# A change to a kernel

A Trainium2 kernel in raw Bass. Each change is traced through the code before it is run; then its result is given, and at the end why.

## The inputs

From the reference program:

~~~python
D_MODEL = 1024
BATCH = 1
SEQ = 512
DEPTH = 1
HEAD_DIM = 64
N_HEADS = 8
N_KV_HEADS = 2
GROUP = N_HEADS // N_KV_HEADS
WINDOW = 128
BLOCK = 128
ATTN_SCALE = HEAD_DIM ** -0.5
ATTN_WIDTH = N_HEADS * HEAD_DIM
KV_WIDTH = N_KV_HEADS * HEAD_DIM
CONV_GROUPS = 8
CONV_WIDTH = CONV_GROUPS * 64
CONV_K = 3
IN_WIDTH = ATTN_WIDTH + 2 * KV_WIDTH + 3 * CONV_WIDTH + 2 * D_MODEL
D_FF = 2816
FFN_CONV_K = 3
NORM_EPS = 1e-5
DEPTH_2 = 2
CHUNK = 64
MIX_WIDTH = D_MODEL
ATT_HEADS = 8
ATT_HEAD_DIM = 64
ATT_WIDTH = ATT_HEADS * ATT_HEAD_DIM
LEFT_CHUNKS = 8
BAND = (LEFT_CHUNKS + 1) * CHUNK
REL_CLIP = 256
RET_HEADS = 4
RET_HEAD_DIM = 128
RET_WIDTH = RET_HEADS * RET_HEAD_DIM
SPLIT_WIDTHS = (ATT_WIDTH, ATT_WIDTH, ATT_WIDTH, ATT_WIDTH,
                RET_WIDTH, RET_WIDTH, RET_WIDTH, RET_WIDTH)
IN_WIDTH_2 = sum(SPLIT_WIDTHS)
EPS = 1e-6
ROPE_BASE = 10000.0
NEG_INF = -1e30
_drawn_inputs = setup_inputs
def setup_inputs(seed=0):
    out = dict(first_inputs(seed))
    for name, value in second_inputs(seed + 1).items():
        if name != "x":
            out[name + "_2"] = value
    return out
def setup_inputs(seed=0):
    import zlib
    import numpy as np
    out = dict(_drawn_inputs(seed))
    spreads = {}
    factors = {'sinks': 7.599, 'ffn_norm': 2.922, 'rel_bias_2': 8.0, 'final_gain_2': 2.867}
    for name, (base, spread) in spreads.items():
        noise = np.random.default_rng([zlib.crc32(name.encode()), seed]).standard_normal(out[name].shape)
        drawn = base * np.exp(spread * noise) if base else spread * noise
        out[name] = __import__('jax').numpy.asarray(drawn.astype(out[name].dtype))
    for name, factor in factors.items():
        out[name] = (out[name] * factor).astype(out[name].dtype)
    return out
~~~

## The kernel

This version passes the check below. Parts that the changes do not touch are left out, as marked.

~~~python
from contextlib import ExitStack
import numpy as np
import concourse.bass as bass
from concourse import mybir
ACT = mybir.ActivationFunctionType
ALU = mybir.AluOpType
F32 = mybir.dt.float32
F32R = mybir.dt.float32r
I32 = mybir.dt.int32
AX = mybir.AxisListType
MASKED = -1e30
ROUND = float(1.5 * 2 ** 23)
WH, WL, Z = 0, 3072, 6144
XH, XL = Z, Z + 4096
QA, QB, K1A, K1B, K2, VV = Z + 8192, Z + 10240, Z + 12288, Z + 12800, Z + 13312, Z + 13824
P1H, P1L = Z + 14848, Z + 15872
MH, ML = Z + 8192, Z + 12288
AH, AL, CH, CL = Z + 16896, Z + 18944, Z + 20992, Z + 23040
GH, GL = Z + 8192, Z + 16384
AV, RVH, RVL = Z + 8192, Z + 12288, Z + 14336
YRH, YRL = AV, AV + 2048
QK = Z + 16384
P2H, P2L = Z + 21504, Z + 23168
YAH, YAL = Z + 24832, Z + 26880
R_COLS = Z + 28928
RAW, H = 0, 3072
ID = 7168
PV = 7296
PV_BIN, PV_CW, PV_FC, PV_G1, PV_G2, PV_GF, PV_GN, PV_SINK, PV_INV = 0, 34, 46, 178, 186, 194, 202, 218, 226
PV_COLS = 227
SMALL = PV + PV_COLS
COS, SIN = 7680, 8192
RB, ACC, T0 = 8704, 9216, 9728
Y = 11264
F_COLS = Y + 6760
XIN, JUNK = Y, Y + 4096
MASK, S1, P1, VF, CC, U1, CV = (Y, Y + 256, Y + 1280, Y + 3328, Y + 3840, Y + 4352, Y + 4864)
TA, TC = S1, S1 + 1024
CG, CVV, TH, TR = Y, Y + 1024, Y + 2048, Y + 2560
SB, PB, DT, HK, SG, OB, RO = (Y, Y + 1280, Y + 2560, Y + 3584, Y + 4608, Y + 5632, Y + 6144)
PARTS = [list(range(0, 8)), list(range(8, 16)), list(range(16, 22))]
RET_SLOTS = ((17, 18), (19, 20), (21, 22), (23, 24))
SLOTS = ["q1", "k1", "g0", "g1", "q2", "k2", "v4", "v5", "g2", "q3", "k3", "g3", "q4", "k4", "v6",
         "v7", "q5", "k5", "g4", "q6", "k6", "q7", "k7", "g5", "g6", "g7"]
def tall(w, c0, nk=8, k0=0):
    return [(w, [(128 * (k0 + k), 128)], c0, 128) for k in range(nk)]
def wide(w, ks, cols):
    return [(w, [(128 * k, 128)], c, 128) for k in ks for c in cols]
def qcols(ks, ts):
    out = []
    for k in ks:
        for t in ts:
            out.append(("w_in", [(128 * k, 128)], 64 * t, 64))
            out.append(("w_in", [(128 * k, 128)], 64 * (4 + t), 64))
    return out
def attn_rows(c0):
    return [("w_attn_branch", [(64 * t, 64), (64 * (4 + t), 64)], c0, 128) for t in range(4)]
def item_col(i, what):
    if i < 4:
        return {"q": 0, "k": 512, "g": 1536}[what] + 128 * i
    return {"q": 2048, "k": 2560, "g": 3584}[what] + 128 * (i - 4)
# ... lines 62 to 112 left out
class Queues:
    def __init__(self):
        self.q = {e: [] for e in ("sync", "scalar", "vector", "gpsimd", "tensor")}
        self.count = {}
        self.at = {}
    def put(self, engine, name, after, fn, sem=None, step=1):
        if name is not None:
            sem = sem or engine
            self.count[sem] = self.count.get(sem, 0) + step
            assert name not in self.at, name
            self.at[name] = (sem, self.count[sem])
        for w in after:
            assert w in self.at, (name, w)
        self.q[engine].append((name, [self.at[w] for w in after], fn, sem, step))
    def A(self, name, after, fn):
        self.put("scalar", name, after, fn)
    def V(self, name, after, fn):
        self.put("vector", name, after, fn)
    def G(self, name, after, fn):
        self.put("gpsimd", name, after, fn)
    def T(self, name, after, fn):
        self.put("tensor", name, after, fn)
    def dma(self, name, after, out, src, sem, engine="sync"):
        self.put(engine, name, after, lambda e: e.dma_start(out, src), sem=sem, step=16)
    def emit(self, engine, e, sems):
        waited = {}
        for name, waits, fn, sem, step in self.q[engine]:
            for s, v in waits:
                if waited.get(s, 0) < v:
                    e.wait_ge(sems[s], v)
                    waited[s] = v
            inst = fn(e)
            if name is not None:
                inst.then_inc(sems[sem], step)
def two_blocks_kernel(nc, w_units, consts, dmat, x, pvec, positions, rel, gain, out, stop=None):
    units = plan()
    keys = [k for k, _ in units]
    widths = [sum(b[3] for b in blocks) for _, blocks in units]
    index = {k: i for i, k in enumerate(keys)}
    NU = len(keys)
    ctx = ExitStack()
    with ctx:
        RA = ctx.enter_context(nc.sbuf_tensor("RA", [128, R_COLS], F32R))
        FA = ctx.enter_context(nc.sbuf_tensor("FA", [128, F_COLS], F32))
        PS = [ctx.enter_context(nc.psum_tensor(f"ps{i}", [128, 512], F32)) for i in range(8)]
        Q = Queues()
        A, V, G, T, dma = Q.A, Q.V, Q.G, Q.T, Q.dma
        def R(c, n=512, p0=0, p1=128):
            return RA[p0:p1, c:c + n]
        def Rf(c, n=512, p0=0, p1=128):
            return RA[p0:p1, c:c + n].bitcast(F32)
        def F(c, n=512, p0=0, p1=128):
            return FA[p0:p1, c:c + n]
        def steps(ap, dims):
            return bass.AP(ap.tensor, ap.offset, [list(ap.ap[0])] + dims)
        def bank(b, n=512, c=0, p0=0, p1=128):
            return PS[b][p0:p1, c:c + n]
        small_next = [SMALL]
        def columns(n):
            c = small_next[0]
            small_next[0] += n
            assert small_next[0] <= COS
            return c
        def copy(dst, src):
            return lambda eng: eng.activation(dst, src, ACT.Copy)
        def func(dst, src, f, scale=1.0, bias=0.0, accum=None):
            if accum is None:
                return lambda eng: eng.activation(dst, src, f, bias=bias, scale=scale)
            return lambda eng: eng.activation(dst, src, f, bias=bias, scale=scale, accum_out=accum)
        def tt(dst, a, b, op):
            return lambda eng: eng.tensor_tensor(dst, a, b, op)
        def sub(dst, a, b):
            return tt(dst, a, b, ALU.subtract)
        def mul(dst, a, b):
            return tt(dst, a, b, ALU.mult)
        def add(dst, a, b):
            return tt(dst, a, b, ALU.add)
        def stt(dst, a, s, b, op0, op1):
            return lambda eng: eng.scalar_tensor_tensor(dst, a, s, b, op0=op0, op1=op1)
        def ts(dst, src, s1, op0, s2=None, op1=None):
            if s2 is None:
                return lambda e: e.tensor_scalar(dst, src, s1, None, op0=op0)
            return lambda e: e.tensor_scalar(dst, src, s1, s2, op0=op0, op1=op1)
        def recip(dst, src):
            return lambda e: e.reciprocal(dst, src)
        def mmul(dst, a, b, start, stop_):
            return lambda e: e.matmul(dst, a, b, start=start, stop=stop_)
        freed, held = {}, set()
        def take(x):
            assert x not in held, x
            held.add(x)
            return freed.pop(x, [])
        def free(x, *names):
            held.discard(x)
            freed[x] = list(names)
        def in_step(chains):
            chains = [c for c in chains if c is not None]
            while chains:
                chains = [c for c in chains if next(c, 0) is None]
        def staggered(chains):
            chains = list(chains)
            for n in range(len(chains) + 1):
                if n < len(chains):
                    next(chains[n], 0)
                if n:
                    in_step([chains[n - 1]])
        later = []
        def catch_up(n):
            in_step([later.pop(0)() for _ in range(min(n, len(later)))])
        midway = []
        def at_half():
            jobs = midway[:]
            del midway[:]
            for job in jobs:
                job()
        issued = [0]
        prepared = [0]
        w_slot = {u: (WH + 1024 * (u % 3), WL + 1024 * (u % 3)) for u in range(NU)}
        f3 = index["f3"]
        for n in range(4):
            w_slot[f3 + n] = (XH + 2048 * n, XH + 2048 * n + 1024)
        w_slot[f3 + 4] = (QK, QK + 1024)
        def load_to(u):
            while issued[0] <= min(u, NU - 1):
                v = issued[0]
                n = widths[v]
                dma(f"raw.{v}", [f"wl.{v - 3}"] if v >= 3 else ["x.3"], F(RAW + 1024 * (v % 3), n),
                    w_units[v][:, 0:n], f"raw{v % 3}")
                issued[0] += 1
        def prepare_to(u):
            while prepared[0] <= min(u, NU - 1):
                v = prepared[0]
                load_to(v)
                n = widths[v]
                h, l = w_slot[v]
                wait = [f"raw.{v}"]
                if 3 <= v < f3:
                    wait.append(f"gemm.{keys[v - 3]}")
                if v == f3:
                    wait.append("gemm.1g7")
                if v == f3 + 4:
                    wait.append("1s.10.1")
                A(f"wh.{v}", wait, copy(R(h, n), F(RAW + 1024 * (v % 3), n)))
                V(f"wl.{v}", [f"wh.{v}"], sub(R(l, n), F(RAW + 1024 * (v % 3), n), Rf(h, n)))
                prepared[0] += 1
                load_to(v + 3)
        def unit(key):
            u = index[key]
            prepare_to(u + 2)
            return u
        def mm3(o, sh, sl, mh, ml, start, stop_, after=(), name=None):
            T(None, after, mmul(o, sh, mh, start, False))
            T(None, [], mmul(o, sh, ml, False, False))
            T(name, [], mmul(o, sl, mh, False, stop_))
        def gemm_tall(key, b, xh, xl, nk=8, xafter=None):
            u = unit(key)
            h, l = w_slot[u]
            for k in range(nk):
                after = [f"wl.{u}"] + take(f"bank{b}") if k == 0 else []
                if xafter is not None:
                    after = after + xafter(k)
                mm3(bank(b), R(h + 128 * k, 128), R(l + 128 * k, 128), R(xh(k)), R(xl(k)),
                    k == 0, k == nk - 1, after, f"gemm.{key}" if k == nk - 1 else None)
                if k == nk // 2 - 1:
                    at_half()
        def gemm_pair(keys_, banks, xh, xl, nk=8, xafter=None):
            us = [unit(keys_[0]), index[keys_[1]]]
            for k in range(nk):
                for key, u, b in zip(keys_, us, banks):
                    h, l = w_slot[u]
                    after = [f"wl.{u}"] + take(f"bank{b}") if k == 0 else []
                    if xafter is not None:
                        after = after + xafter(k)
                    mm3(bank(b), R(h + 128 * k, 128), R(l + 128 * k, 128), R(xh(k)), R(xl(k)),
                        k == 0, k == nk - 1, after, f"gemm.{key}" if k == nk - 1 else None)
                at_half()
        def gemm_wide(key, ks, banks, xh, xl, first, last, xafter):
            u = unit(key)
            h, l = w_slot[u]
            for i, k in enumerate(ks):
                for m, b in enumerate(banks):
                    after = xafter(k)
                    if i == 0 and m == 0:
                        after = after + [f"wl.{u}"]
                    if first and i == 0:
                        after = after + take(f"bank{b}")
                    c = 512 * i + 128 * m
                    fin = i == 1 and m == len(banks) - 1
                    mm3(bank(b), R(h + c, 128), R(l + c, 128), R(xh(k)), R(xl(k)),
                        first and i == 0, last and i == 1, after, f"gemm.{key}" if fin else None)
                if i == 0:
                    at_half()
        def token_major(key, ks, places, colw, first, last, xafter=None):
# ... lines 306 to 329 left out
        def next_bank(banks):
            b = banks[ring[0] % len(banks)]
            ring[0] += 1
            return b
        tr = [0]
        def t_slot():
            s = tr[0] % 3
            tr[0] += 1
            return T0 + 512 * s, f"t{s}"
        def turn_squares(tag, src, b, after):
            for t in range(4):
                T(f"{tag}.sT" if t == 3 else None, after + ["ident"] + take(f"bank{b}") if t == 0 else [],
                  lambda e, t=t: e.transpose(bank(b, 128, 128 * t), F(src + 128 * t, 128), F(ID, 128)))
        def sum_squares(tag, b, dst):
            V(f"{tag}.ss", [f"{tag}.sT"], lambda e: e.tensor_reduce(
                F(dst, 4), bank(b).rearrange("p (t f) -> p t f", t=4), AX.X, ALU.add))
            free(f"bank{b}", f"{tag}.ss")
        def col_rstd(tag, ms, dst, tmp, after, n=4):
            A(f"{tag}.s", after, func(F(tmp, n), F(ms, n), ACT.Sqrt))
            V(f"{tag}.r", [f"{tag}.s"], recip(F(dst, n), F(tmp, n)))
            V(f"{tag}.t", [f"{tag}.r"], mul(F(tmp, n), F(ms, n), F(dst, n)))
            V(f"{tag}.u", [f"{tag}.t"], stt(F(tmp, n), F(tmp, n), -0.5, F(dst, n), ALU.mult, ALU.mult))
            V(tag, [f"{tag}.u"], stt(F(dst, n), F(tmp, n), 1.5, F(dst, n), ALU.add, ALU.mult))
        def bit_rstd(tag, ss, ms, dst, tmp, after, scale, eps, E=G):
            if ss is not None:
                E(f"{tag}.m", after, ts(F(ms, 4), F(ss, 4), scale, ALU.mult, eps, ALU.add))
                after = [f"{tag}.m"]
            y, t = F(dst, 4), F(tmp, 4)
            E(f"{tag}.b", after, lambda e: e.tensor_copy(t, F(ms, 4).bitcast(I32)))
            E(f"{tag}.c", [f"{tag}.b"], ts(t, t, -0.5, ALU.mult, float(0x5F3759DF), ALU.add))
            E(f"{tag}.d", [f"{tag}.c"], lambda e: e.tensor_copy(y.bitcast(I32), t))
            prev = f"{tag}.d"
            for n in range(3):
                last = tag if n == 2 else f"{tag}.y{n}"
                E(f"{tag}.t{n}", [prev], mul(t, F(ms, 4), y))
                if E is V:
                    V(f"{tag}.u{n}", [f"{tag}.t{n}"], stt(t, t, -0.5, y, ALU.mult, ALU.mult))
                    V(last, [f"{tag}.u{n}"], stt(y, t, 1.5, y, ALU.add, ALU.mult))
                else:
                    G(f"{tag}.u{n}", [f"{tag}.t{n}"], mul(t, t, y))
                    G(f"{tag}.v{n}", [f"{tag}.u{n}"], ts(t, t, -0.5, ALU.mult, 1.5, ALU.add))
                    G(last, [f"{tag}.v{n}"], mul(y, t, y))
                prev = last
        def spread(tag, col, b, after):
            for t in range(4):
                T(tag if t == 3 else None, after + ["ident"] + take(f"bank{b}") if t == 0 else [],
                  lambda e, t=t: e.transpose(bank(b, 128, 128 * t), F(col + t, 1).to_broadcast([128, 128]),
                                             F(ID, 128)))
        def finish():
            with nc.Block() as block:
                sems = {s: ctx.enter_context(nc.semaphore(f"s_{s}")) for s in Q.count}
                @block.sync
                def _(e):
                    Q.emit("sync", e, sems)
                    for s in sorted(Q.count):
                        if s.startswith("out") or stop:
                            e.wait_ge(sems[s], Q.count[s])
                @block.scalar
                def _(e):
                    Q.emit("scalar", e, sems)
                @block.vector
                def _(e):
                    Q.emit("vector", e, sems)
                @block.gpsimd
                def _(e):
                    Q.emit("gpsimd", e, sems)
                @block.tensor
                def _(e):
                    Q.emit("tensor", e, sems)
        dma("ident", [], F(ID, 128), consts[0], "c0")
        for t in range(4):
            dma(f"x.{t}", [], F(XIN + 1024 * t, 1024), x[0, 128 * t:128 * t + 128, :], f"x{t}")
            if t == 1:
                dma("pvec", [], F(PV, PV_COLS), pvec, "c1")
        dma("raw.0", ["x.1"], F(RAW, widths[0]), w_units[0], "raw0")
        issued[0] = 1
        HB, NSINK, SS, MS, RC, TMP = columns(16), columns(8), columns(4), columns(4), columns(4), columns(4)
        V("one", [], lambda e: e.memset(F(TMP, 4), 1.0))
        A("table", ["one"], func(F(RC, 4), F(TMP, 4), ACT.Sqrt))
        V("nsink", ["pvec"], ts(F(NSINK, 8), F(PV + PV_SINK, 8), -1.0, ALU.mult))
        V("hb", ["pvec"], ts(F(HB, 16), F(PV + PV_BIN + 18, 16), 0.5, ALU.mult))
        for t in range(4):
            A(f"ss.{t}", [f"x.{t}"] + ([f"ss.{t - 1}"] if t else []), func(
                F(JUNK, 1024), F(XIN + 1024 * t, 1024), ACT.Square, accum=F(SS + t, 1)))
            for half in range(2):
                b = 2 * t + half
                for k in range(4):
                    c = XIN + 1024 * t + 512 * half + 128 * k
                    T(f"xT.{b}" if k == 3 else None,
                      [f"x.{t}", "ident"] + take(f"bank{b}") if k == 0 else [],
                      lambda e, c=c, b=b, k=k: e.transpose(bank(b, 128, 128 * k), F(c, 128), F(ID, 128)))
                dst = steps(F(H + 2048 * half + 128 * t, 128), [[512, 4], [1, 128]])
                src = bank(b).rearrange("p (k t) -> p k t", k=4)
                if b == 6:
                    V("ms", ["ss.3"], ts(F(MS, 4), F(SS, 4), 1.0 / 1024, ALU.mult, 1e-5, ALU.add))
                    col_rstd("rc", MS, RC, TMP, ["ms"])
                if b < 7:
                    V(f"h0.{b}", [f"xT.{b}"], lambda e, d=dst, s=src: e.tensor_copy(d, s))
                else:
                    A(f"h0.{b}", [f"xT.{b}"], copy(dst, src))
                free(f"bank{b}", f"h0.{b}")
        prepare_to(0)
        spread("rb", RC, 0, ["rc"])
        def first_operand(k):
            t, tn = t_slot()
            V(f"xn.{k}", ["rb", "h0.7", "h0.6", "pvec"] + take(tn),
              stt(F(t), F(H + 512 * k), F(PV + PV_G1 + k, 1), bank(0), ALU.mult, ALU.mult))
            A(f"xh.{k}", [f"xn.{k}"], copy(R(XH + 512 * k), F(t)))
            yield
            (G if k % 2 else V)(f"xl.{k}", [f"xh.{k}"], sub(R(XL + 512 * k), F(t), Rf(XH + 512 * k)))
            free(tn, f"xl.{k}")
            if k in (1, 3):
                prepare_to(k // 2 + 1)
        staggered(first_operand(k) for k in range(8))
        free("bank0", "xn.7")
        if stop == "p0":
            return finish()
        xh = lambda k: XH + 512 * k
        xl = lambda k: XL + 512 * k
        def stacked_q(key, b, qa, qb, after, bias=None, scale=1.0):
            for n, (q, p) in enumerate(((qa, 0), (qb, 64))):
                src = bank(b, 512, 0, p, p + 64)
                f = ACT.Copy if bias is None else ACT.Identity
                bb = 0.0 if bias is None else F(bias, 1, p, p + 64)
                A(f"{key}.h{n}", after, func(R(q, 512, p, p + 64), src, f, scale=scale, bias=bb))
            yield
            for n, (q, p) in enumerate(((qa, 0), (qb, 64))):
                src = bank(b, 512, 0, p, p + 64)
                dst, hi = R(q, 512, 64 - p, 128 - p), Rf(q, 512, p, p + 64)
                if bias is None:
                    fn = stt(dst, src, scale, hi, ALU.mult, ALU.subtract)
                else:
                    fn = stt(dst, src, F(bias, 1, p, p + 64), hi, ALU.add, ALU.subtract)
                V(f"{key}.l{n}", [f"{key}.h1"], fn)
            free(f"bank{b}", f"{key}.l1")
        def stacked_k(key, b, k1a, k1b, k2, after, bias=None):
            n = 0
            for k1, p in ((k1a, 0), (k1b, 64)):
                for d in (p, 64 - p):
                    src = bank(b, 512, 0, p, p + 64)
                    f = ACT.Copy if bias is None else ACT.Identity
                    bb = 0.0 if bias is None else F(bias, 1, p, p + 64)
                    A(f"{key}.h{n}", after, func(R(k1, 512, d, d + 64), src, f, bias=bb))
                    n += 1
            yield
            for n, (k1, p) in enumerate(((k1a, 0), (k1b, 64))):
                src = bank(b, 512, 0, p, p + 64)
                dst, hi = R(k2, 512, p, p + 64), Rf(k1, 512, p, p + 64)
                if bias is None:
                    fn = sub(dst, src, hi)
                else:
                    fn = stt(dst, src, F(bias, 1, p, p + 64), hi, ALU.add, ALU.subtract)
                V(f"{key}.l{n}", [f"{key}.h3"], fn)
            free(f"bank{b}", f"{key}.l1")
        def stacked_scores(o, q, k1, k2, head, i, k0, nk, after, name):
            p = 64 * head
            T(None, after, mmul(o, R(q + 128 * i, 128), R(k1 + k0, nk), True, False))
            T(name, [], mmul(o, R(q + 128 * i, 128, p, p + 64), R(k2 + k0, nk, p, p + 64), False, True))
        def stacked_v(key, b, dst, after):
            src = bank(b).rearrange("p (h d) -> p h d", h=8)
            d = lambda c: steps(R(dst + c, 64), [[128, 8], [1, 64]])
            return src, d(0), d(64)
        qb = [1, 2, 3, 4]
        bin_ = PV + PV_BIN
        for g in range(4):
            gemm_wide(f"q.w{g}", [2 * g, 2 * g + 1], qb, xh, xl, g == 0, g == 3, lambda k: [f"xl.{k}"])
        dma("mask", ["ss.3", "xT.7"], F(MASK, 256), consts[1:3].rearrange("a p q -> p a q"), "c2")
        gemm_tall("k", 5, xh, xl)
        staggered(stacked_q(f"q{m}", qb[m], QA + 512 * m, QB + 512 * m, ["gemm.q.w3"], bin_ + m) for m in range(4))
        gemm_tall("v", 6, xh, xl)
        in_step([stacked_k("k", 5, K1A, K1B, K2, ["gemm.k"], bin_ + 4)])
        A("vf", ["gemm.v"], func(F(VF), bank(6), ACT.Identity, bias=F(bin_ + 5, 1)))
        free("bank6", "vf")
        stages = [(n, g) for n in range(4) for g in range(2)]
        DEN, ND, RD, SE = columns(8), columns(8), columns(8), columns(8)
        small = lambda base, s, n=4: F(base + 4 * (s % 2), n)
        def a_scores(s):
            n, g = stages[s]
            k0 = 128 * max(n - 1, 0)
            nk = 128 * (n + 1) - k0
            for t in range(4):
                b = 4 + t // 2
                after = take(f"bank{b}") if t % 2 == 0 else []
                if s == 0:
                    after = after + ["k.l1", "q3.l1"]
                stacked_scores(bank(b, nk, 256 * (t % 2)), (QA, QB)[g] + 512 * t, (K1A, K1B)[g], K2, g, n,
                               k0, nk, after, f"S.{s}.{t}")
        def a_softmax(s):
# ... lines 518 to 542 left out
        def a_transpose(s):
            n, g = stages[s]
            pb = P1 + 1024 * (s % 2)
            for j in range(2 if n else 1):
                b = 6 + j
                for t in range(4):
                    after = [f"pn.{s}.3"] + take(f"bank{b}") if t == 0 else []
                    T(f"pT.{s}.{j}" if t == 3 else None, after, lambda e, t=t, j=j, b=b: e.transpose(
                        bank(b, 128, 128 * t), F(pb + 256 * t + 128 * j, 128), F(ID, 128)))
            for t in range(4):
                free(f"p1.{s % 2}.{t}", f"pT.{s}.{1 if n else 0}")
        def a_split(s):
            n, g = stages[s]
            blocks = range(2 if n else 1)
            for j in blocks:
                A(f"pTh.{s}.{j}", [f"pT.{s}.{j}"] + take(f"pt1.{j}"), copy(R(P1H + 512 * j), bank(6 + j)))
            yield
            for j in blocks:
                V(f"pTl.{s}.{j}", [f"pTh.{s}.{j}"], sub(R(P1L + 512 * j), bank(6 + j), Rf(P1H + 512 * j)))
                free(f"bank{6 + j}", f"pTl.{s}.{j}")
# ... lines 563 to 575 left out
        def both_halves(tag, after, head, dst):
            p, o = 64 * head, 64 - 64 * head
            A(f"{tag}.o", after, func(F(dst, 512, p, p + 64), bank(3, 512, 0, o, o + 64), ACT.Copy))
            yield
            V(tag, [f"{tag}.o"], add(F(dst, 512, p, p + 64), F(dst, 512, p, p + 64), bank(3, 512, 0, p, p + 64)))
            free("bank3", tag)
        def a_finish(s):
            n, g = stages[s]
            p0, p1 = 64 * g, 64 * g + 64
            t, tn = t_slot()
            yield from both_halves(f"as.{s}", [f"at.{s}"] + take(tn), g, t)
            d = lambda c: steps(R(c + 128 * n, 128, p0, p1), [[512, 4], [1, 128]])
            src = F(t, 512, p0, p1).rearrange("p (t q) -> p t q", t=4)
            A(f"ah.{s}", [f"as.{s}"], copy(d(AH), src))
            yield
            V(f"al.{s}", [f"ah.{s}"], sub(d(AL), src, d(AH).bitcast(F32)))
            free(tn, f"al.{s}")
# ... lines 593 to 697 left out
        if stop == "merged":
            return finish()
        def squares(tag, m, after, acc, engine=V):
            if m == 0:
                A(f"{tag}q.0", after + take(tag), func(F(acc), F(H), ACT.Square))
                return
            t, tn = t_slot()
            A(f"{tag}q.{m}", after + take(tn), func(F(t), F(H + 512 * m), ACT.Square))
            engine(f"{tag}a.{m}", [f"{tag}q.{m}", f"{tag}q.0"] + ([f"{tag}a.{m - 1}"] if m > 1 else []),
                   add(F(acc), F(acc), F(t)))
            free(tn, f"{tag}a.{m}")
        def residual(done, b, m, gain_col, tag, xread):
            V(f"{tag}h.{m}", [done], stt(F(H + 512 * m), bank(b), 0.5, F(H + 512 * m), ALU.mult, ALU.add))
            free(f"bank{b}", f"{tag}h.{m}")
            squares(tag, m, [f"{tag}h.{m}"], ACC, G)
            gain = F(PV + gain_col + m, 1)
            A(f"{tag}g.{m}", [f"{tag}h.{m}", xread], func(R(xh(m)), F(H + 512 * m), ACT.Copy, scale=gain))
            yield
            V(f"{tag}l.{m}", [f"{tag}g.{m}"], stt(R(xl(m)), F(H + 512 * m), gain, Rf(xh(m)), ALU.mult, ALU.subtract))
        def normalise(tag, k, gain_col, read):
            t, tn = t_slot()
            V(f"{tag}.f{k}", take(tn), stt(F(t), F(H + 512 * k), F(gain_col + k, 1), F(RB), ALU.mult, ALU.mult))
            A(f"{tag}.h{k}", [f"{tag}.f{k}", read], copy(R(xh(k)), F(t)))
            yield
            V(f"{tag}.l{k}", [f"{tag}.h{k}"], sub(R(xl(k)), F(t), Rf(xh(k))))
            free(tn, f"{tag}.l{k}")
        mh = lambda k: MH + 512 * k
        ml = lambda k: ML + 512 * k
        def project(tag, banks, xh, xl, nk, xafter, job):
            gemm_pair([f"{tag}0", f"{tag}1"], banks[:2], xh, xl, nk, xafter)
            later.append(lambda: job(0, banks[0]))
            later.append(lambda: job(1, banks[1]))
            for m in range(2, 8):
                gemm_tall(f"{tag}{m}", banks[m], xh, xl, nk)
                later.append(lambda m=m: job(m, banks[m]))
                catch_up(2)
        project("o", [next_bank(B8) for _ in range(8)], mh, ml, 8, lambda k: [f"ml.{k}"],
                lambda m, b: residual(f"gemm.o{m}", b, m, PV_G2, "n2", "gemm.gc7"))
        if stop == "wout":
            return finish()
        act_of = lambda j: j if j < 16 else j - 16
        def ffn_half(j, w, b, done, first=False):
            cb = (CG, CVV)[w] + 512 * (j % 2)
            nm = "gv"[w]
            tap = lambda i: F(PV + PV_FC + 3 * (j + 22 * w) + i, 1)
            u = lambda n: bank(b, n)
            tn = None
# ... lines 745 to 768 left out
        def half_job(j, w, b, done, first=False):
            yield from ffn_half(j, w, b, done, first)
            if w:
                yield from ffn_act(j)
        ub = [next_bank(B8) for _ in range(4)]
        sb_, rb_ = next_bank(B8), next_bank(B8)
        raw_x = lambda k: [f"n2l.{k}"]
        for g in range(4):
            gemm_wide(f"u.w{g}", [2 * g, 2 * g + 1], ub, xh, xl, g == 0, g == 3, raw_x)
            if g == 0:
                turn_squares("n2", ACC, sb_, ["n2a.7"])
                free("n2", "n2.sT")
                sum_squares("n2", sb_, SS)
                bit_rstd("n2.rc", SS, MS, RC, TMP, ["n2.ss"], 1.0 / 1024, 1e-5, V)
            if g == 1:
                spread("n2.rb", RC, rb_, ["n2.rc"])
                A("rn2", ["n2.rb"], copy(F(RB), bank(rb_)))
                free(f"bank{rb_}", "rn2")
            if g >= 2:
                staggered(normalise("x2", k, PV + PV_G2, f"gemm.u.w{k // 2}") for k in range(4 * g - 8, 4 * g - 4))
        for j in range(2):
            for w in range(2):
                later.append(lambda j=j, w=w: half_job(j, w, ub[2 * j + w], "gemm.u.w3", True))
        def up_pair(j):
            for w, nm in ((0, "ug"), (1, "uv")):
                b = next_bank(B8)
                gemm_tall(f"{nm}{j}", b, xh, xl, 8, (lambda k: [f"x2.l{k}"]) if j == 2 else None)
                later.append(lambda b=b, w=w, nm=nm: half_job(j, w, b, f"gemm.{nm}{j}"))
                catch_up(2 if w == 0 and j % 2 == 0 and len(later) > 1 else 1)
        posw, t_a, t_b, t_c, t_d, t_e = (TR + 512 * i for i in range(6))
        dma("pos", ["mc.7"], F(posw).bitcast(I32), positions.rearrange("(o n) -> o n", o=1).to_broadcast([128, 512]), "c3")
        G("tr.p", ["pos"], lambda e: e.tensor_copy(F(t_a), F(posw).bitcast(I32)))
        gi = [0]
        def g_step(fn):
            prev = f"tr.{gi[0]}" if gi[0] else "tr.p"
            gi[0] += 1
            G(f"tr.{gi[0]}", [prev], fn)
        ang, hi_, lo_, acc, prod, whole = F(t_a), F(t_b), F(t_c), F(t_d), F(t_e), F(posw)
        g_step(ts(ang, ang, F(PV + PV_INV, 1), ALU.mult))
# ... lines 808 to 827 left out
        TWO_PI = 6.2831845
        def trig():
            A("cos", [trig_ready], func(F(COS), prod, ACT.Sin, scale=TWO_PI))
            A("sin.a", [trig_ready], func(F(SIN, 512, 0, 64), F(t_d, 512, 0, 64), ACT.Sin, scale=TWO_PI))
            A("sin", ["sin.a"], func(F(SIN, 512, 64, 128), F(t_d, 512, 64, 128), ACT.Sin, scale=-TWO_PI))
        gh = lambda j: GH + 512 * act_of(j)
        gl = lambda j: GL + 512 * act_of(j)
        def down(part, m, b):
            V(f"d{part}h.{m}", [f"gemm.d{part}.{m}"], stt(F(H + 512 * m), bank(b), 0.5, F(H + 512 * m), ALU.mult, ALU.add))
            free(f"bank{b}", f"d{part}h.{m}")
# ... lines 838 to 885 left out
        for l in range(2):
# ... lines 887 to 890 left out
            for g in range(4):
                token_major(f"{l}v{g}", [2 * g, 2 * g + 1], [(t, 0) for t in range(4)], 512,
                            g == 0, g == 3, xready)
                if g == 0 and l == 0:
# ... lines 895 to 899 left out
                    V("f1.ms", ["f1.ss"], ts(F(MS, 4), F(SS, 4), 1.0 / 1024, ALU.mult, 1e-5, ALU.add))
                    V("f2.a", ["f2.ss"], ts(F(MS2, 4), F(SS2, 4), 1.0 / 1024, ALU.mult))
                    V("f2.b", ["f1.ms"], ts(F(RC2, 4), F(MS, 4), eps, ALU.mult))
                    V("f2.ms", ["f2.a", "f2.b"], add(F(MS2, 4), F(MS2, 4), F(RC2, 4)))
                    bit_rstd("0rcol", None, MS2, R12, TMP, ["f2.ms"], None, None, V)
                    bit_rstd("f1.rc", None, MS, RC, TMP2, ["f1.ms"], None, None)
                if g == 0 and l == 1:
                    turn_squares("n3", ACC, 4, ["n3a.7"])
                    free("n3", "n3.sT")
                    free("acc", "n3.sT")
                    sum_squares("n3", 4, SS)
                    bit_rstd("1rcol", SS, MS, RC, TMP, ["n3.ss"], 1.0 / 1024, eps, V)
                if g == 1:
                    spread(f"{pre}rb", rcol, 4, [f"{pre}rcol"])
                    A(f"{pre}rn", [f"{pre}rb"], copy(F(RB), bank(4)))
                    free("bank4", f"{pre}rn")
                if g == 2 and l == 0:
                    spread("r1b", RC, 5, ["f1.rc"])
                if g >= 2:
                    staggered(normalise(f"{pre}x", k, gcol, f"gemm.{l}v{k // 2}") for k in range(4 * g - 8, 4 * g - 4))
                    if g == 2 and l == 0:
                        A("r1", ["r1b"], copy(F(OB), bank(5)))
                        free("bank5", "r1")
                    for k in range(4 * g - 8, 4 * g - 4):
                        if l == 0:
                            hk = F(H + 512 * k)
                            G(f"z.{k}", [f"f1q.{k}", f"0x.f{k}"], ts(hk, hk, F(PV + PV_GF + k, 1), ALU.mult))
                            G(f"x1.{k}", ["r1", f"z.{k}"], mul(hk, hk, F(OB)))
            if l == 0:
                free("ob", "x1.7")
            normed = lambda k: [f"{pre}x.l{k}"]
            gemm_tall(f"{l}q0", 6, xh, xl, 8, normed)
            for t in range(4):
                src, dh, dl = stacked_v("av", t, AV + 1024 * t, [])
                rc = F(rcol + t, 1)
                A(f"{pre}avh.{t}", [f"gemm.{l}v3", f"{pre}rcol"], func(dh, src, ACT.Copy, scale=rc))
                V(f"{pre}avl.{t}", [f"{pre}avh.{t}"], stt(dl, src, rc, dh.bitcast(F32), ALU.mult, ALU.subtract))
                free(f"bank{t}", f"{pre}avl.{t}")
            def item_cols(i):
                base = QK + 2560 * (i % 2)
                return [base + 512 * n for n in range(5)]
# ... lines 941 to 964 left out
            def evac_gate(i, b, key):
                t, tn = t_slot()
                A(f"{key}.t", [f"gemm.{key}"] + take(tn), func(F(t), bank(b), ACT.Tanh, scale=0.5))
                yield
                V(f"{pre}gt.{i}", [f"{key}.t"] + take(f"sg{i % 2}"), stt(
                    F(SG + 512 * (i % 2)), F(t), 1.0, bank(b), ALU.add, ALU.mult))
                free(f"bank{b}", f"{pre}gt.{i}")
                free(tn, f"{pre}gt.{i}")
            def load_head(h):
                if h < 8:
                    src = bass.AP(rel.tensor, rel.offset + (l * 8 + h) * 768 + 129, [[1, 128], [1, 512]])
                    dma(f"{pre}hk.{h}", take(f"hk{h % 2}") + ["sin"], F(HK + 512 * (h % 2)), src, f"hk{h % 2}")
                else:
                    dma(f"{pre}D.{h}", take(f"dt{h % 2}") + ["sin"], F(DT + 512 * (h % 2)), dmat[h - 8], f"dt{h % 2}")
# ... lines 979 to 1037 left out
            def half_turn(h, half):
                for n, i in enumerate(((3, 0), (2, 1))[half]):
                    if h >= 8:
                        continue
                    b = 6 + n
                    for j in range(i + 1):
                        after = [f"{pre}pn.{h}.{i}"] + take(f"bank{b}") if j == 0 else []
                        T(f"{pre}pT.{h}.{i}" if j == i else None, after, lambda e, i=i, j=j, b=b: e.transpose(
                            bank(b, 128, 128 * j), F(PB + hoff[i] + 128 * j, 128), F(ID, 128)))
                    free(f"pb{i}", f"{pre}pT.{h}.{i}")
# ... lines 1048 to 1094 left out
                        def split():
                            A(f"{pre}yh.{p}", [f"{pre}yg.{p}"], copy(R(YAH + 512 * p), F(t)))
                            G(f"{pre}yl.{p}", [f"{pre}yh.{p}"], sub(R(YAL + 512 * p), F(t), Rf(YAH + 512 * p)))
                            free(tn, f"{pre}yl.{p}")
# ... lines 1099 to 1104 left out
                def statistics():
                    turn_squares(f"{pre}n{h}", RO, 7, [f"{pre}oq.{h}"])
                    free("ro", f"{pre}n{h}.sT")
                    sum_squares(f"{pre}n{h}", 7, SS)
                    bit_rstd(f"{pre}n{h}", SS, MS, RC, TMP, [f"{pre}n{h}.ss"], 1.0 / 128, eps, V)
                    if l == 1 and h == 11:
                        midway.append(lambda: midway.append(scale_and_gate))
                    else:
                        midway.append(scale_and_gate)
# ... lines 1114 to 1121 left out
                    def split():
                        A(f"{pre}yh.{i}", [f"{pre}yg.{i}", f"{pre}o.7"], copy(R(YRH + 512 * n), F(t)))
                        V(f"{pre}yl.{i}", [f"{pre}yh.{i}"], sub(R(YRL + 512 * n), F(t), Rf(YRH + 512 * n)))
                        free(tn, f"{pre}yl.{i}")
# ... lines 1126 to 1191 left out
                    def evacuate(name=name, i=i, b=b, key=key):
                        yield from evac_gate(i, b, key) if name[0] == "g" else evac_qk(i, name[0], b, key)
# ... lines 1194 to 1249 left out
            FS = columns(12)
            FG = RAW
            def f_piece(t, n, half, c0, w, done):
                c = xtm[t] + 512 * half + c0
                b = fb[t][half] if c0 == 0 else fb[0][0]
                V(f"fx.{t}.{n}", [done, f"xm.{t}.{half}"], stt(
                    F(c, w), bank(b, w), 0.5, F(c, w), ALU.mult, ALU.add))
                free(f"bank{b}", f"fx.{t}.{n}")
                q, qn = t_slot()
                A(f"fq.{t}.{n}", [f"fx.{t}.{n}"] + take(qn), func(
                    F(q, w), F(c, w), ACT.Square, accum=F(FS + 3 * t + n, 1)))
                free(qn, f"fq.{t}.{n}")
# ... lines 1262 to 1315 left out
    ident = np.eye(128, dtype=np.float32)
# ... lines 1317 to 1332 left out
    src = {"w_in": a["w_in"][0], "w_attn_branch": a["w_attn_branch"][0], "w_conv_branch": a["w_conv_branch"][0],
           "w_out": a["w_out"][0], "w_up": a["w_up"][0], "w_down": a["w_down"][0]}
# ... lines 1335 to 1347 left out
    consts, dm, inv = host_constants()
# ... lines 1349 to 1367 left out
def kernel(**inputs):
    import concourse.bacc as _bacc
    from concourse.bass_utils import run_bass_kernel_spmd as _run
    arrays = lay_out(inputs)
    nc = _bacc.Bacc("TRN2", target_bir_lowering=False, num_devices=1)
    args = [nc.dram_tensor(n, v.shape, mybir.dt.from_np(v.dtype), kind="ExternalInput").ap()
            for n, v in arrays.items()]
    args.append(nc.dram_tensor("out0", (1, 512, 1024), F32, kind="ExternalOutput").ap())
    two_blocks_kernel(nc, *args)
    r = _run(nc, [arrays], core_ids=[0])
    return r.results[0]["out0"]
~~~

## The check

Each version is built for the chip and then run in the instruction-level simulator with its race detector on. The run must end, and the outputs must be finite and agree with the reference within bounds. A version can fail by a data race, a semaphore race, a deadlock, NaN or inf, wrong values, a read of memory that it has not written, or a refusal by the build. The simulator fills memory that was never written with NaN and refuses most reads of bytes that still belong to an earlier tile.

## Change 1, to the kernel above

~~~diff
--- before.py
+++ after.py
@@ -236,7 +236,7 @@
             while issued[0] <= min(u, NU - 1):
                 v = issued[0]
                 n = widths[v]
-                dma(f"raw.{v}", [f"wl.{v - 3}"] if v >= 3 else ["x.3"], F(RAW + 1024 * (v % 3), n),
+                dma(f"raw.{v}", [f"wl.{v - 3}"] if v >= 3 else [], F(RAW + 1024 * (v % 3), n),
                     w_units[v][:, 0:n], f"raw{v % 3}")
                 issued[0] += 1
         def prepare_to(u):
@@ -397,71 +397,68 @@
                 def _(e):
                     Q.emit("tensor", e, sems)
         dma("ident", [], F(ID, 128), consts[0], "c0")
-        for t in range(4):
-            dma(f"x.{t}", [], F(XIN + 1024 * t, 1024), x[0, 128 * t:128 * t + 128, :], f"x{t}")
-            if t == 1:
-                dma("pvec", [], F(PV, PV_COLS), pvec, "c1")
-        dma("raw.0", ["x.1"], F(RAW, widths[0]), w_units[0], "raw0")
-        issued[0] = 1
+        x_cols = x[0].rearrange("(t p) c -> p t c", t=4)
+        def load_x(j):
+            dma(f"x.{j}", [], steps(F(XIN + 256 * j, 256), [[1024, 4], [1, 256]]),
+                x_cols[:, :, 256 * j:256 * j + 256], f"x{j}")
+        load_x(0)
+        dma("pvec", [], F(PV, PV_COLS), pvec, "c1")
+        load_to(0)
+        load_x(1)
+        load_to(1)
+        load_x(2)
+        load_x(3)
+        load_to(2)
         HB, NSINK, SS, MS, RC, TMP = columns(16), columns(8), columns(4), columns(4), columns(4), columns(4)
+        SQ = columns(8)
         V("one", [], lambda e: e.memset(F(TMP, 4), 1.0))
-        A("table", ["one"], func(F(RC, 4), F(TMP, 4), ACT.Sqrt))
+        A("table", ["one"], func(F(RC, 4), F(TMP, 4), ACT.Exp))
+        xh = lambda k: XH + 512 * k
+        xl = lambda k: XL + 512 * k
+        xt_bank = lambda k: (0, 5, 6, 7)[k % 4]
+        def turn_x(k):
+            for t in range(4):
+                b = xt_bank(k)
+                T(f"xT.{k}" if t == 3 else None, [f"x.{k // 2}", "ident"] + take(f"bank{b}") if t == 0 else [],
+                  lambda e, t=t, b=b: e.transpose(bank(b, 128, 128 * t), F(XIN + 1024 * t + 128 * k, 128), F(ID, 128)))
+        def first_operand(k):
+            b, gain = xt_bank(k), F(PV + PV_G1 + k, 1)
+            A(f"xh.{k}", [f"xT.{k}", "pvec"], func(R(xh(k)), bank(b), ACT.Copy, scale=gain))
+            yield
+            V(f"xl.{k}", [f"xh.{k}"], stt(R(xl(k)), bank(b), gain, Rf(xh(k)), ALU.mult, ALU.subtract))
+        def keep_x(k):
+            b = xt_bank(k)
+            A(f"h0.{k}", [f"xT.{k}"], copy(F(H + 512 * k), bank(b)))
+            free(f"bank{b}", f"xl.{k}", f"h0.{k}")
+        def square_x(half):
+            for t in range(4):
+                A(f"ss.{half}.{t}", [f"x.{2 * half}", f"x.{2 * half + 1}"] , func(
+                    F(JUNK, 512), F(XIN + 1024 * t + 512 * half, 512), ACT.Square, accum=F(SQ + 4 * half + t, 1)))
+        for k in range(4):
+            turn_x(k)
+        staggered(first_operand(k) for k in range(2))
+        prepare_to(0)
+        staggered(first_operand(k) for k in range(2, 4))
+        for k in range(4):
+            keep_x(k)
+        square_x(0)
         V("nsink", ["pvec"], ts(F(NSINK, 8), F(PV + PV_SINK, 8), -1.0, ALU.mult))
         V("hb", ["pvec"], ts(F(HB, 16), F(PV + PV_BIN + 18, 16), 0.5, ALU.mult))
-        for t in range(4):
-            A(f"ss.{t}", [f"x.{t}"] + ([f"ss.{t - 1}"] if t else []), func(
-                F(JUNK, 1024), F(XIN + 1024 * t, 1024), ACT.Square, accum=F(SS + t, 1)))
-            for half in range(2):
-                b = 2 * t + half
-                for k in range(4):
-                    c = XIN + 1024 * t + 512 * half + 128 * k
-                    T(f"xT.{b}" if k == 3 else None,
-                      [f"x.{t}", "ident"] + take(f"bank{b}") if k == 0 else [],
-                      lambda e, c=c, b=b, k=k: e.transpose(bank(b, 128, 128 * k), F(c, 128), F(ID, 128)))
-                dst = steps(F(H + 2048 * half + 128 * t, 128), [[512, 4], [1, 128]])
-                src = bank(b).rearrange("p (k t) -> p k t", k=4)
-                if b == 6:
-                    V("ms", ["ss.3"], ts(F(MS, 4), F(SS, 4), 1.0 / 1024, ALU.mult, 1e-5, ALU.add))
-                    col_rstd("rc", MS, RC, TMP, ["ms"])
-                if b < 7:
-                    V(f"h0.{b}", [f"xT.{b}"], lambda e, d=dst, s=src: e.tensor_copy(d, s))
-                else:
-                    A(f"h0.{b}", [f"xT.{b}"], copy(dst, src))
-                free(f"bank{b}", f"h0.{b}")
-        prepare_to(0)
-        spread("rb", RC, 0, ["rc"])
-        def first_operand(k):
-            t, tn = t_slot()
-            V(f"xn.{k}", ["rb", "h0.7", "h0.6", "pvec"] + take(tn),
-              stt(F(t), F(H + 512 * k), F(PV + PV_G1 + k, 1), bank(0), ALU.mult, ALU.mult))
-            A(f"xh.{k}", [f"xn.{k}"], copy(R(XH + 512 * k), F(t)))
-            yield
-            (G if k % 2 else V)(f"xl.{k}", [f"xh.{k}"], sub(R(XL + 512 * k), F(t), Rf(XH + 512 * k)))
-            free(tn, f"xl.{k}")
-            if k in (1, 3):
-                prepare_to(k // 2 + 1)
-        staggered(first_operand(k) for k in range(8))
-        free("bank0", "xn.7")
-        if stop == "p0":
-            return finish()
-        xh = lambda k: XH + 512 * k
-        xl = lambda k: XL + 512 * k
-        def stacked_q(key, b, qa, qb, after, bias=None, scale=1.0):
+        def stacked_q(key, b, qa, qb, after, bias=None, scale=1.0, src=None):
+            of = (lambda p: bank(b, 512, 0, p, p + 64)) if src is None else (lambda p: F(src[0], 512, p, p + 64))
             for n, (q, p) in enumerate(((qa, 0), (qb, 64))):
-                src = bank(b, 512, 0, p, p + 64)
                 f = ACT.Copy if bias is None else ACT.Identity
                 bb = 0.0 if bias is None else F(bias, 1, p, p + 64)
-                A(f"{key}.h{n}", after, func(R(q, 512, p, p + 64), src, f, scale=scale, bias=bb))
+                A(f"{key}.h{n}", after, func(R(q, 512, p, p + 64), of(p), f, scale=scale, bias=bb))
             yield
             for n, (q, p) in enumerate(((qa, 0), (qb, 64))):
-                src = bank(b, 512, 0, p, p + 64)
                 dst, hi = R(q, 512, 64 - p, 128 - p), Rf(q, 512, p, p + 64)
                 if bias is None:
-                    fn = stt(dst, src, scale, hi, ALU.mult, ALU.subtract)
+                    fn = stt(dst, of(p), scale, hi, ALU.mult, ALU.subtract)
                 else:
-                    fn = stt(dst, src, F(bias, 1, p, p + 64), hi, ALU.add, ALU.subtract)
+                    fn = stt(dst, of(p), F(bias, 1, p, p + 64), hi, ALU.add, ALU.subtract)
                 V(f"{key}.l{n}", [f"{key}.h1"], fn)
-            free(f"bank{b}", f"{key}.l1")
+            free(f"bank{b}" if src is None else src[1], f"{key}.l1")
         def stacked_k(key, b, k1a, k1b, k2, after, bias=None):
             n = 0
             for k1, p in ((k1a, 0), (k1b, 64)):
@@ -489,13 +486,40 @@
             src = bank(b).rearrange("p (h d) -> p h d", h=8)
             d = lambda c: steps(R(dst + c, 64), [[128, 8], [1, 64]])
             return src, d(0), d(64)
+        def normalise(tag, k, gain_col, ready, read):
+            t, tn = t_slot()
+            V(f"{tag}.f{k}", [ready] + take(tn), stt(F(t), F(H + 512 * k), F(gain_col + k, 1), F(RB), ALU.mult, ALU.mult))
+            A(f"{tag}.h{k}", [f"{tag}.f{k}", read], copy(R(xh(k)), F(t)))
+            yield
+            V(f"{tag}.l{k}", [f"{tag}.h{k}"], sub(R(xl(k)), F(t), Rf(xh(k))))
+            free(tn, f"{tag}.l{k}")
         qb = [1, 2, 3, 4]
         bin_ = PV + PV_BIN
         for g in range(4):
             gemm_wide(f"q.w{g}", [2 * g, 2 * g + 1], qb, xh, xl, g == 0, g == 3, lambda k: [f"xl.{k}"])
-        dma("mask", ["ss.3", "xT.7"], F(MASK, 256), consts[1:3].rearrange("a p q -> p a q"), "c2")
-        gemm_tall("k", 5, xh, xl)
-        staggered(stacked_q(f"q{m}", qb[m], QA + 512 * m, QB + 512 * m, ["gemm.q.w3"], bin_ + m) for m in range(4))
+            if g == 0:
+                for k in range(4, 8):
+                    turn_x(k)
+                staggered(first_operand(k) for k in range(4, 8))
+                for k in range(4, 8):
+                    keep_x(k)
+                square_x(1)
+                V("ss", ["ss.0.3", "ss.1.3"], add(F(SS, 4), F(SQ, 4), F(SQ + 4, 4)))
+                bit_rstd("rc", SS, MS, RC, TMP, ["ss"], 1.0 / 1024, 1e-5, V)
+            if g == 1:
+                spread("rb", RC, 0, ["rc"])
+                A("rn", ["rb"], copy(F(RB), bank(0)))
+                free("bank0", "rn")
+            if g >= 2:
+                staggered(normalise("x0", k, PV + PV_G1, "rn", f"gemm.q.w{k // 2}") for k in range(4 * g - 8, 4 * g - 4))
+        dma("mask", ["ss.1.3", "xT.7"], F(MASK, 256), consts[1:3].rearrange("a p q -> p a q"), "c2")
+        gemm_tall("k", 5, xh, xl, 8, lambda k: [f"x0.l{k}"])
+        def q_evacuate(m):
+            t, tn = t_slot()
+            V(f"qn.{m}", ["gemm.q.w3"] + take(tn), mul(F(t), bank(qb[m]), F(RB)))
+            free(f"bank{qb[m]}", f"qn.{m}")
+            yield from stacked_q(f"q{m}", qb[m], QA + 512 * m, QB + 512 * m, [f"qn.{m}"], bin_ + m, src=(t, tn))
+        staggered(q_evacuate(m) for m in range(4))
         gemm_tall("v", 6, xh, xl)
         in_step([stacked_k("k", 5, K1A, K1B, K2, ["gemm.k"], bin_ + 4)])
         A("vf", ["gemm.v"], func(F(VF), bank(6), ACT.Identity, bias=F(bin_ + 5, 1)))
@@ -714,13 +738,6 @@
             A(f"{tag}g.{m}", [f"{tag}h.{m}", xread], func(R(xh(m)), F(H + 512 * m), ACT.Copy, scale=gain))
             yield
             V(f"{tag}l.{m}", [f"{tag}g.{m}"], stt(R(xl(m)), F(H + 512 * m), gain, Rf(xh(m)), ALU.mult, ALU.subtract))
-        def normalise(tag, k, gain_col, read):
-            t, tn = t_slot()
-            V(f"{tag}.f{k}", take(tn), stt(F(t), F(H + 512 * k), F(gain_col + k, 1), F(RB), ALU.mult, ALU.mult))
-            A(f"{tag}.h{k}", [f"{tag}.f{k}", read], copy(R(xh(k)), F(t)))
-            yield
-            V(f"{tag}.l{k}", [f"{tag}.h{k}"], sub(R(xl(k)), F(t), Rf(xh(k))))
-            free(tn, f"{tag}.l{k}")
         mh = lambda k: MH + 512 * k
         ml = lambda k: ML + 512 * k
         def project(tag, banks, xh, xl, nk, xafter, job):
@@ -785,7 +802,7 @@
                 A("rn2", ["n2.rb"], copy(F(RB), bank(rb_)))
                 free(f"bank{rb_}", "rn2")
             if g >= 2:
-                staggered(normalise("x2", k, PV + PV_G2, f"gemm.u.w{k // 2}") for k in range(4 * g - 8, 4 * g - 4))
+                staggered(normalise("x2", k, PV + PV_G2, "rn2", f"gemm.u.w{k // 2}") for k in range(4 * g - 8, 4 * g - 4))
         for j in range(2):
             for w in range(2):
                 later.append(lambda j=j, w=w: half_job(j, w, ub[2 * j + w], "gemm.u.w3", True))
@@ -916,7 +933,7 @@
                 if g == 2 and l == 0:
                     spread("r1b", RC, 5, ["f1.rc"])
                 if g >= 2:
-                    staggered(normalise(f"{pre}x", k, gcol, f"gemm.{l}v{k // 2}") for k in range(4 * g - 8, 4 * g - 4))
+                    staggered(normalise(f"{pre}x", k, gcol, f"{pre}rn", f"gemm.{l}v{k // 2}") for k in range(4 * g - 8, 4 * g - 4))
                     if g == 2 and l == 0:
                         A("r1", ["r1b"], copy(F(OB), bank(5)))
                         free("bank5", "r1")
~~~

### Trace

1. The hunks, in order.
- `load_to`: units 0 to 2 lose the `x.3` wait.
- Prologue: x arrives as four column blocks on `x0`..`x3`, interleaved with `load_to(0..2)`. `SQ` adds 8 columns. The warm-up function becomes `Exp`. `turn_x`, `first_operand`, `keep_x` and `square_x` use banks 0, 5, 6, 7, XH/XL, H and JUNK.
- `stacked_q` gains `src`, an SBUF source plus the slot to free.
- `normalise` moves up and gains `ready`.
- The q loop: late turns, `bit_rstd`, `spread`, `rn` into RB, `x0` normalisation; then `q_evacuate`.
- Two later `normalise` calls pass `rn2` and `{pre}rn`.

2. Are the loads right? `x_cols` is [128, 4, 1024], and block j is columns 256j..256j+255. The destination is `[[1024, 4], [1, 256]]` from XIN+256j, also [128, 4, 256]. `turn_x(k)` reads XIN+1024t+128k: k=0 and 1 lie in block 0, k=4 in block 2, k=7 in block 3, and the wait is `x.{k // 2}`. `square_x(1)` reads columns 512..1023, which are blocks 2 and 3, and waits on both. `raw.0..2` go to RAW+0, 1024 and 2048, disjoint from XIN and each with its own semaphore; `raw.3` waits for `wl.0`. These places close.

3. Banks. k=0..3 use 0, 5, 6, 7, and k=4 uses 0 again. `free(f"bank{b}", f"xl.{k}", f"h0.{k}")` makes the turn of k=4 wait for both readers of k=0. The q matmuls hold banks 1 to 4. `spread("rb", RC, 0, ...)` takes bank 0 after `xl.4` and `h0.4`; `gemm_tall("k", 5)` waits for `xl.5` and `h0.5`, and v in bank 6 for k=6. No write meets a live reader.

4. Readers of one bank on two engines: V's `xl.k` waits for `xh.k`, but A's `h0.k` waits only for `xT.k`. ACT order is xh.0, xh.1, wh.0, xh.2, xh.3, h0.0..h0.3; VectorE order is one, xl.0, xl.1, wl.0, xl.2, xl.3. No wait puts `h0.2` on bank 6 after `xl.2`. The Trainium skill's PSUM page counts two engines reading one bank and quadrant at once as a collision. For `h0.3`, three ACT copies stand between `xh.3` and it, so overlap depends on VectorE lagging. An ordering gap is present, though both sides are reads.

5. JUNK. The removed code wrote it with `[f"x.{t}"] + ([f"ss.{t - 1}"] if t else [])`, so every ACT write waited for the previous one. The new line is `A(f"ss.{half}.{t}", [f"x.{2 * half}", f"x.{2 * half + 1}"] , func(F(JUNK, 512), ...`. For half 0, t=0..3 all write JUNK columns 0..511 on all 128 partitions, and the waits are only the x DMAs. At t=1 both x semaphores are already in `waited`, so `emit` puts no wait at all between ss.0.0 and ss.0.1. The same holds for t=2 and t=3.

6. Does an indirect wait order those writes? A wait that ACT makes on work depending on ss.0.0 would do it. Nothing sits between the four instructions, and the first listener is V's `ss`, after all eight. For half 1, ACT's waits on xT.4..7 lead back through VectorE's `xl.0`..`xl.3` and ACT's `h0.0`..`h0.3`, and the latter precede ss.0.0 on ACT; they prove nothing about ss.0.3. So the writes of 512 fp32 per partition are bare write-after-write pairs on one engine. The Trainium skill says ScalarE's queue is strict FIFO, which states dispatch order. Its VectorE page measures stale same-engine reads without a semaphore, also for a ScalarE accumulator output. JUNK is never read, so values would not suffer; but two writes to the same bytes lack the wait that the old code gave them. Follows to an unordered pair.

7. The accumulators: SQ+4·half+t are eight distinct columns. `V("ss", ["ss.0.3", "ss.1.3"], ...)` waits for the ACT count, which includes all eight. SS, MS, RC and TMP: `table` read TMP and wrote RC on ACT before those squares, so V's later `rc.b` and `rc.d` come after it. Each step of `bit_rstd` waits for the one before. Closed.

8. Normalisation. `rn` is later on ACT than every `h0.k`, so `x0.f{k}` reads finished H. `x0.h{k}` overwrites XH after `gemm.q.w{k // 2}`: at g=2, k=0..3 need w0 and w1; at g=3, k=4..7 need w2 and w3. `x0.l{k}` follows `x0.h{k}`, hence that gemm too. The k gemm waits on `x0.l{k}` per k and v follows it on TensorE.

9. Mathematics of q: its operand is gain times x, and `qn.m` multiplies each token column by RB, so the rstd factor arrives before the bias. `stacked_q` then reads F(t): `h0` and `h1` wait for `qn`, `l` for `h1`. The two SBUF inputs of `l` and its pointer scalar all start at p, the same quadrant. The slot is freed at `l1`. The order closes, and `q3.l1` still exists for `a_scores`.

10. The mask DMA overwrites XIN columns 0..255 and waits for `ss.1.3` and `xT.7`, the last readers on both engines. Columns: 157 lie between SMALL (7523) and COS (7680). The allocations in the printed part reach 48 here, 80 after DEN..SE and 92 with FS; some allocations are left out.

11. The forecast. Shapes, values and bank reuse hold. The weak places are the JUNK writes without the former chain, present on every schedule, and the `h0.k`/`xl.k` reads of one bank, dependent on timing. The first should be met first, as a data race reported on JUNK; the doubt is whether in-order ACT writes count as ordered.

Verdict before the run: it fails with a data race (chance of passing: 32 in 100).

### Result

The version failed with a data race.

~~~text
PsumBankConflict: PSUM bank conflict (core 0): Activation READ(ps0) and the earlier DVE READ(ps0) both use PSUM bank 0, partitions 0-31, and nothing orders them: the earlier instruction is DVE instruction #2 and engine Activation is only synchronized with DVE instructions through #1.
Prior Instruction I-2222 : DVE TensorScalarPtr wait:S[s_scalar]>=2 out=[dt.float32r@RA_set+10240:[[35072, 128], [1, 512]]] in=[dt.float32@ps0_set:[[512, 128], [1, 512]], dt.float32@FA_set+7474:[[18024, 128], [1, 1]], dt.float32@RA_set+6144:[[35072, 128], [1, 512]]] op0=AluOpType.mult reverse0=False op1=AluOpType.subtract reverse1=False apply_transpose=False is_tensor_scalar_addr=False is_scalar_tensor_tensor=True is_tensor_tensor_scan=False negate_second_output=False  update:S[s_vector]++1
Current Instruction I-537 : ACT Activation out=[dt.float32@FA_set+3072:[[18024, 128], [1, 512]]] in=[dt.float32@ps0_set:[[512, 128], [1, 512]], 0, 1, 0] func=ActivationFunctionType.Copy  update:S[s_scalar]++1
~~~

## Trying a fix

Step 4 found this fault: DVE #2 is `xl.0` reading ps0, the Activation is `h0.0`, and Activation knows DVE only through #1, `one`. `h0.k` must wait for `xl.k`, for all eight k. Step 5's unchained JUNK writes, later in ACT's queue, also regain their waits.

~~~diff
--- before.py
+++ after.py
@@ -429,9 +429,9 @@
         def keep_x(k):
             b = xt_bank(k)
-            A(f"h0.{k}", [f"xT.{k}"], copy(F(H + 512 * k), bank(b)))
+            A(f"h0.{k}", [f"xl.{k}"], copy(F(H + 512 * k), bank(b)))
             free(f"bank{b}", f"xl.{k}", f"h0.{k}")
         def square_x(half):
             for t in range(4):
-                A(f"ss.{half}.{t}", [f"x.{2 * half}", f"x.{2 * half + 1}"] , func(
+                A(f"ss.{half}.{t}", [f"x.{2 * half}", f"x.{2 * half + 1}"] + ([f"ss.{half}.{t - 1}"] if t else ["ss.0.3"] * half), func(
                     F(JUNK, 512), F(XIN + 1024 * t + 512 * half, 512), ACT.Square, accum=F(SQ + 4 * half + t, 1)))
         for k in range(4):
~~~

`xl.k` waits for `xh.k`, which waits for `xT.k`, so the new wait orders both readers and keeps the turn before the copy. Every `xl.k` is queued before `keep_x(k)` and needs only earlier ACT work, so no cycle arises. The chain orders all eight JUNK writes and adds no semaphore count. The remaining doubt is a fault in left-out lines or in the moved normalisation, which the stop at `h0.0` could have hidden. Chance of passing: 86 in 100.

The patched version passed the check.

The run confirms that waiting on `xl.{k}` cures the bank fault (the patched version was not run on a chip). `h0.k` now starts only after `xl.k` has read the bank, and the change is otherwise kept. The run does not show whether the JUNK chain was needed, since no run tested that hunk alone; it restores the order that the removed `ss` lines had.

## Why change 1 failed

The rule that decides the case is in the message and in the Trainium skill's PSUM page: two engines on one bank and quadrant must be ordered, reads against reads included. Before the change each `h0` bank had a single reading engine, and `stacked_q` made VectorE wait for `h1`.

On a chip an overlap raises PSUM_COLLISION and can return wrong data. Here it depends on VectorE lagging (not run).

The trace in hindsight. The first cause ranked was not the reported one. Step 4 held the real fault, though it used bank 6 as the example.

Step 11 is false twice. "The first should be met first, as a data race reported on JUNK": the report is on ps0, and `h0.0` precedes `ss.0.0` on Activation. "Dependent on timing" is wrong for the checker, which objects to the missing order itself.

Two smaller slips change no conclusion. Step 1 has units 0 to 2 lose the `x.3` wait, but the old code issued `raw.0` on its own line with `["x.1"]`; only units 1 and 2 waited on `x.3`. Step 6 calls V's `ss` the first listener, but by the shared Activation count `wl.1` already waits past `ss.0.3`, since it waits for `wh.1`, which Activation issues later; Activation does not wait on `wl.1` before the second half.

Whether the JUNK pairs of step 5 would be reported is not settled: the failing run stopped before them, and the patched version chains all eight writes.

To carry over. When a change makes two engines access the same 32-partition quadrant of one PSUM bank, check that some wait, direct or through other work, orders one access after the other. This holds for two reads as well, since a shared wait on the producer does not order reads against each other.
